# Trunk block: LRU, GLA and delta-net branches, then a squared-ReLU MLP

A Trainium2 kernel in Tile, and a series of changes to it. Each change is traced through the code, then its result is given.

The kernel runs one block on 256 tokens of width 2048: three recurrent branches, a gated merge, an output projection with normalisation, and an MLP with a second normalisation. Most weight tiles are loaded by DMA as a `Job`, split by ScalarE and VectorE into a high and a low part, and multiplied on TensorE in three products that accumulate in PSUM. `run_jobs` prepares the next job before the current job's matmuls and advances the branch generators in between through `pump`. Most large tiles share the 23 slots of tag `b4`, small ones use `t1` and `t2`, and the accumulators use four PSUM banks each of tags `mm` and `mx`. Semaphores come from the accesses to each tile, and a slot passes on once every use of its tile has ended.

## The inputs

The reference program's inputs, by name, type and shape:

~~~text
x: float32 [1, 256, 2048]
w_in: float32 [1, 2048, 15392]
lru_conv_w: float32 [1, 4, 1024]
lru_conv_b: float32 [1, 1024]
lru_wa: float32 [1, 16, 64, 64]
lru_ba: float32 [1, 1024]
lru_wi: float32 [1, 16, 64, 64]
lru_bi: float32 [1, 1024]
lru_lambda: float32 [1, 1024]
gla_wa2: float32 [1, 16, 512]
gla_ba2: float32 [1, 512]
gla_norm_g: float32 [1, 256]
dn_conv_w: float32 [1, 4, 3072]
dn_a_log: float32 [1, 8]
dn_dt_bias: float32 [1, 8]
dn_norm_g: float32 [1, 128]
w_branch: float32 [1, 3, 1024, 2048]
b_gate: float32 [1, 3, 2048]
w_out: float32 [1, 2048, 2048]
ln1_g: float32 [1, 2048]
ln1_b: float32 [1, 2048]
mlp_w1: float32 [1, 2048, 8192]
mlp_b1: float32 [1, 8192]
mlp_w2: float32 [1, 8192, 2048]
mlp_b2: float32 [1, 2048]
ln2_g: float32 [1, 2048]
ln2_b: float32 [1, 2048]
~~~

## The kernel

This version passes the check below. Parts that the changes do not touch are left out, as marked.

~~~python
from contextlib import ExitStack
import concourse.bass as bass
import concourse.tile as tile
from concourse import mybir
from concourse._compat import with_exitstack
F32 = mybir.dt.float32
F32R = mybir.dt.float32r
U32 = mybir.dt.uint32
AF = mybir.ActivationFunctionType
ALU = mybir.AluOpType
P = 128
D = 2048
T = 256
KT = D // P
NT = T // P
FF = 4 * D
W = D // 2
ALPHA = 2.0 ** 0.25
LN_EPS = 1e-5
NORM_EPS = 1e-6
GELU_C = 0.7978845608028654
C_LRU_W = 0
C_LRU_B = C_LRU_W + 32
C_LRU_BA = C_LRU_B + 8
C_LRU_BI = C_LRU_BA + 8
C_DN_W = C_LRU_BI + 8
C_BA2 = C_DN_W + 96
C_GLA_G = C_BA2 + 4
C_DN_G = C_GLA_G + 2
# ... lines 30 to 32 left out
C_DTB = C_BB1 + 16
C_SGN = C_DTB + 1
NPAR = C_SGN + 1
K_ID = 0
K_U = 128
K_SL = 256
K_GM = 384
K_M1 = 512
K_M2 = 640
K_ONE = 768
K_SCAN = 896
NCON = K_SCAN + 256
L_LAM = 0
L_ALOG = 8
NLAT = 9
R_ALR = 0
R_B = 32
R_A = 64
@with_exitstack
def trunk_kernel(ctx, tc, xw, xtok, par, lat, con, wab, wa2, wB, wV, wR, wZ, wG, wBr, wO, w1, w2, rows, bg, out):
    nc = tc.nc
    ve, sc, te, gp = nc.vector, nc.scalar, nc.tensor, nc.gpsimd
    const = ctx.enter_context(tc.tile_pool(name="const", bufs=1))
    big = ctx.enter_context(tc.tile_pool(name="big", bufs=1))
    wp = ctx.enter_context(tc.tile_pool(name="wp", bufs=3))
    b4 = ctx.enter_context(tc.tile_pool(name="b4", bufs=23))
    sm = ctx.enter_context(tc.tile_pool(name="sm", bufs=3))
    ps = ctx.enter_context(tc.tile_pool(name="ps", bufs=4, space=bass.MemoryType.PSUM))
    dr = ctx.enter_context(tc.tile_pool(name="dr", bufs=2, space=bass.MemoryType.DRAM))
    def mm_tile(name):
        return ps.tile([P, 512], F32, tag="mm", name=name)
    def mx_tile(name):
        return ps.tile([P, 512], F32, tag="mx", name=name)
    def b4_tile(name, shape, dt=F32):
        return b4.tile(shape, dt, tag="b4", name=name)
    def t2_tile(name, shape, dt=F32):
        return sm.tile(shape, dt, tag="t2", name=name, bufs=8)
    def t1_tile(name, shape, dt=F32):
        return sm.tile(shape, dt, tag="t1", name=name, bufs=7)
    def split(raw, hi, lo):
        i1 = sc.copy(hi, raw)
        i2 = ve.tensor_tensor(lo, raw, hi.bitcast(F32), ALU.subtract)
        return i1, i2
    def pairs(name):
        t = [big.tile([P, 8, 2, T], F32R, tag="xx", name=f"{name}{i}", bufs=2) for i in range(2)]
        return t, [v[:, :, 0, :] for v in t], [v[:, :, 1, :] for v in t]
    xx, xh, xl = pairs("xx")
    class Job:
        def __init__(self, src, nk, mm, evac):
            self.src, self.nk, self.mm, self.evac = src, nk, mm, evac
    def load(job):
        job.raw = wp.tile([P, job.nk, P], F32, tag="raw", name="raw")
        nc.sync.dma_start(job.raw, job.src)
    def prep(job, keep=False):
        job.hi, job.lo = [], []
        for a in range(0, job.nk, 8):
            if keep:
                hi, lo = b4_tile("hik", [P, 8, P], F32R), b4_tile("lok", [P, 8, P], F32R)
            else:
                hi = wp.tile([P, 8, P], F32R, tag="hi", name="hi")
                lo = wp.tile([P, 8, P], F32R, tag="lo", name="lo")
            split(job.raw[:, a:a + 8, :], hi, lo)
            job.hi.append(hi)
            job.lo.append(lo)
    def flat(v):
        return v.rearrange("p a t -> p (a t)")
    def mmB(acc, job, r, part, start, stop):
        hi, lo = job.hi[part], job.lo[part]
        for k in range(8):
            te.matmul(acc, lhsT=hi[:, k, :], rhs=flat(r[:, k]), start=start and k == 0, stop=False)
        for k in range(8):
            te.matmul(acc[:, :T], lhsT=lo[:, k, :], rhs=r[:, k, 0, :], start=False, stop=stop and k == 7)
    def both(acc, dst=None):
        s = dst if dst is not None else t1_tile("sum", [P, T])
        sc.copy(s, acc[:, T:])
        ve.tensor_tensor(s, acc[:, :T], s, ALU.add)
        return s
    def jobB(src, evac, r=None):
        r = r or xx
        job = Job(src, 8 * len(r), None, None)
        def mm():
            acc = mm_tile("accB")
            n = len(r)
            for i in range(n):
                mmB(acc, job, r[i], i, i == 0, i == n - 1)
            evac(acc)
        job.mm = mm
        return job
    live = []
    def pump(dve, act):
        for gen in list(live):
            while dve > 0 and act > 0:
                try:
                    c = next(gen)
                except StopIteration:
                    live.remove(gen)
                    break
                if c is None:
                    break
                dve -= c[0]
                act -= c[1]
    def finish():
        while live:
            pump(1e9, 1e9)
# ... lines 137 to 145 left out
    pt = const.tile([P, NPAR], F32, name="pt")
# ... lines 147 to 161 left out
    ct = const.tile([P, NCON], F32, name="ct")
    lt = const.tile([P, NLAT], F32, name="lt")
    wa2_sb = const.tile([16, 512], F32, name="wa2_sb")
    wab_sb = [b4_tile(f"wab{i}", [P, 8, P]) for i in range(2)]
    def load_consts():
        nc.sync.dma_start(ct, con)
        nc.sync.dma_start(lt, lat)
        nc.sync.dma_start(wa2_sb, wa2)
        ve.tensor_copy(SLr, SL)
        ve.tensor_copy(ONEr, ONE)
    def load_wab():
        for i in range(2):
            nc.sync.dma_start(wab_sb[i], wab[:, 8 * i:8 * i + 8, :])
    ident = ct[:, K_ID:K_ID + P]
    U = ct[:, K_U:K_U + P]
    SL = ct[:, K_SL:K_SL + P]
    GM = ct[:, K_GM:K_GM + P].bitcast(U32)
    M1 = ct[:, K_M1:K_M1 + P]
    M2 = ct[:, K_M2:K_M2 + P]
    ONE = ct[:, K_ONE:K_ONE + P]
    SCAN = ct[:, K_SCAN:K_SCAN + 256]
    def col(c):
        return pt[:, c:c + 1]
    SLr = const.tile([P, P], F32R, name="SLr")
    ONEr = const.tile([P, P], F32R, name="ONEr")
    eps = const.tile([P, 4], F32, name="eps")
# ... lines 188 to 191 left out
    g4 = const.tile([P, 3], F32, name="g4")
    ve.tensor_scalar(g4, pt[:, C_GLA_G:C_GLA_G + 3], 0.25, None, ALU.mult)
    zs = const.tile([P, T], F32, name="zs")
    gtok = const.tile([P, NT, 8], F32, name="gtok")
    btok = const.tile([P, NT, 8], F32, name="btok")
    egr0 = const.tile([P, 8], F32, name="egr0")
    egc1 = const.tile([P, 8], F32, name="egc1")
    negc1 = const.tile([P, 8], F32, name="negc1")
    sp8 = const.tile([P, 8], F32, name="sp8")
    gk = []
    def evac_small(acc):
        ve.tensor_scalar(zs, both(acc), col(C_DTB), col(C_SGN), ALU.add, ALU.mult)
        live.append(gen_small())
    def gen_small():
# ... lines 206 to 223 left out
        lw = sm.tile([P, 5, 8], F32, tag="lw", name="lw", bufs=1)
# ... lines 225 to 231 left out
        acol = sm.tile([P, 1], F32, tag="acol", name="acol", bufs=1)
# ... lines 233 to 286 left out
        yield (1.2, 3)
    def to_branch(src, hi, lo):
        sc.copy(hi, src)
        ve.tensor_tensor(lo, src, hi.bitcast(F32), ALU.subtract)
    def to_branch_scaled(src, g, hi, lo):
        sc.activation(hi, src, AF.Copy, scale=g)
        ve.scalar_tensor_tensor(lo, src, g, hi.bitcast(F32), ALU.mult, ALU.subtract)
    yh = {}
    yl = {}
    def y_alloc(b):
        yh[b] = [b4_tile(f"yh{b}_{i}", [P, 4, T], F32R) for i in range(2)]
        yl[b] = [b4_tile(f"yl{b}_{i}", [P, 4, T], F32R) for i in range(2)]
    lru = {}
    def conv(acc, dst, c0, bias=None):
        if bias is None:
            sc.activation(dst, acc, AF.Copy, scale=col(c0 + 3))
        else:
            sc.activation(dst, acc, AF.Identity, scale=col(c0 + 3), bias=bias)
        for s in range(1, 4):
            ve.scalar_tensor_tensor(dst[:, s:], acc[:, :T - s], col(c0 + 3 - s), dst[:, s:], ALU.mult, ALU.add)
    def evac_lru_x(k):
        def f(acc):
            if k % 4 == 0:
                lru["xc", k // 4] = b4_tile("xc", [P, 4, T])
            conv(both(acc), lru["xc", k // 4][:, k % 4, :], C_LRU_W + 4 * k, col(C_LRU_B + k))
        return f
    def evac_lru_y(k):
        def f(acc):
            if k % 4 == 0:
                lru["y", k // 4] = b4_tile("yb", [P, 4, T])
            both(acc, lru["y", k // 4][:, k % 4, :])
            if k % 4 == 3:
                live.append(gen_lru(k // 4))
        return f
    def gen_lru(hf):
        xc, yb = lru["xc", hf], lru["y", hf]
        R = b4_tile("lruR", [P, 4, T])
        I = b4_tile("lruI", [P, 4, T])
        A = b4_tile("lruA", [P, 4, T])
        H = b4_tile("lruH", [P, 4, T])
# ... lines 327 to 367 left out
    def evac_gla_q(h):
        def f(acc):
            if h == 0:
                gla["qe"] = b4_tile("qe", [P, 4, T])
            ve.scalar_tensor_tensor(gla["qe"][:, h, :], both(acc), P ** -0.5, gla["eb"][:, h, :], ALU.mult, ALU.mult)
        return f
    def evac_gla_k(h):
        def f(acc):
            if h == 0:
                gla["ke"] = b4_tile("ke", [P, 4, T])
                gla["kd"] = b4_tile("kd", [P, 4, T])
            acc = both(acc)
            ve.tensor_tensor(gla["ke"][:, h, :], acc, gla["enb"][:, h, :], ALU.mult)
            ve.tensor_tensor(gla["kd"][:, h, :], acc, gla["ekd"][:, h, :], ALU.mult)
        return f
    def silu2(acc, dst, use_act=True):
        t = t1_tile("th", [P, T])
        sc.activation(t, acc, AF.Tanh, scale=0.5)
        ve.scalar_tensor_tensor(dst, t, 1.0, acc, ALU.add, ALU.mult)
    def jobs_tok(src, nkg, rows_of, evac, nm):
        accs = []
        jobs = []
        for kg in range(nkg):
            job = Job(src[kg], 16, None, None)
            def mm(job=job, kg=kg):
                if kg == 0:
                    accs.extend(mm_tile(nm) for _ in range(NT))
                for k4 in range(4):
                    k = 4 * kg + k4
                    hi = job.hi[k4 // 2].rearrange("p k c -> p (k c)")[:, (k4 % 2) * 512:(k4 % 2) * 512 + 512]
                    lo = job.lo[k4 // 2].rearrange("p k c -> p (k c)")[:, (k4 % 2) * 512:(k4 % 2) * 512 + 512]
                    rh, rl = rows_of(k)
                    for tt in range(NT):
                        sh, sl = rh[:, tt * P:(tt + 1) * P], rl[:, tt * P:(tt + 1) * P]
                        te.matmul(accs[tt], lhsT=sh, rhs=hi, start=k == 0, stop=False)
                        te.matmul(accs[tt], lhsT=sl, rhs=hi, start=False, stop=False)
                        te.matmul(accs[tt], lhsT=sh, rhs=lo, start=False, stop=k == 4 * nkg - 1)
                if kg == nkg - 1:
                    for tt in range(NT):
                        evac(tt, accs[tt])
# ... lines 408 to 410 left out
    def x_rows(k):
        return xh[k // 8][:, k % 8, :], xl[k // 8][:, k % 8, :]
    def evac_gla_v(nh):
        def f(tt, acc):
            if nh == 0:
                gla["v", tt] = b4_tile(f"v{tt}", [P, 4, 256])
            (sc.copy if tt else ve.tensor_copy)(
                gla["v", tt].rearrange("p h c -> p (h c)")[:, nh * 512:(nh + 1) * 512], acc)
        return f
    def evac_silu(dic, nm, nh, after=None):
        def f(tt, acc):
            if nh == 0:
                dic[nm, tt] = b4_tile(nm, [P, 1024])
            t = t2_tile("th", [P, 512])
            sc.activation(t, acc, AF.Tanh, scale=0.5)
            ve.scalar_tensor_tensor(dic[nm, tt][:, nh * 512:(nh + 1) * 512], t, 1.0, acc, ALU.add, ALU.mult)
            if nh == 1 and tt == NT - 1 and after:
                live.append(after())
        return f
    def gen_gla():
        yield None
        qe, ke, kd, eb = gla["qe"], gla["ke"], gla["kd"], gla["eb"]
        ss = sm.tile([P, NT, 4], F32, tag="gss", name="gss", bufs=1)
        rs = sm.tile([P, NT, 4], F32, tag="grs", name="grs", bufs=1)
# ... lines 435 to 437 left out
        for tt in range(NT):
            p = mx_tile("p_kd")
            for h in range(4):
                te.transpose(p[:, h * P:(h + 1) * P], kd[:, h, tt * P:(tt + 1) * P], ident)
            kt[tt] = t2_tile("kdt", [P, 4, P])
            sc.copy(kt[tt].rearrange("p h c -> p (h c)"), p)
            p = mx_tile("p_att")
# ... lines 445 to 454 left out
        SS = [b4_tile(f"gS{c}", [P, 4, 256]) for c in range(3)]
        for hp in range(2):
            S = {c + 1: SS[c][:, 2 * hp:2 * hp + 2, :] for c in range(3)}
            for c in range(3):
# ... lines 459 to 464 left out
                for j in range(2):
                    h = 2 * hp + j
                    if c == 0:
                        sc.copy(S[1][:, j, :], p[:, j * T:(j + 1) * T])
                    else:
                        ve.scalar_tensor_tensor(S[c + 1][:, j, :], S[c][:, j, :],
                                                eb[:, h, 64 * c + 63:64 * c + 64], p[:, j * T:(j + 1) * T],
# ... lines 472 to 474 left out
        for hp in range(2):
            S = {c + 1: SS[c][:, 2 * hp:2 * hp + 2, :] for c in range(3)}
            for tt in range(NT):
                p = mx_tile("p_go")
                for j in range(2):
                    h = 2 * hp + j
                    ov = p[:, j * T:(j + 1) * T]
                    if tt:
                        te.matmul(ov, lhsT=att[tt][:, h, :], rhs=gla["v", tt][:, h, :], start=True, stop=False)
                    for c in (2 * tt, 2 * tt + 1):
                        r = slice(64 * (c % 2), 64 * (c % 2) + 64)
# ... lines 486 to 488 left out
                        if c:
                            te.matmul(ov[r, :], lhsT=qe[:, h, 64 * c:64 * c + 64], rhs=S[c][:, j, :],
                                      start=False, stop=True)
                if hp == 0:
                    o[tt] = b4_tile("go", [P, 4, 256])
# ... lines 494 to 519 left out
    def evac_dn(kind, h):
        def f(acc):
            k = {"q": 0, "k": 8, "v": 16}[kind] + h
            c = t1_tile("cv", [P, T])
            conv(both(acc), c, C_DN_W + 4 * k)
            if kind == "v":
                if h == 0:
                    for tt in range(NT):
                        dn["v"][tt] = b4_tile(f"dv{tt}", [P, 8, P])
                if h % 4 == 0:
                    dn["vc"] = b4_tile("vc", [P, 4, T])
                silu2(c, dn["vc"][:, h % 4, :])
                if h % 4 == 3:
                    live.append(gen_dn_v(h // 4, dn["vc"]))
            else:
                if kind == "k" and h % 2 == 0:
                    dn["qk"][h // 2] = b4_tile(f"qk{h // 2}", [P, 2, 2, T])
                silu2(c, dn["qk"][h // 2][:, h % 2, 0 if kind == "k" else 1, :])
                if kind == "q" and h % 4 == 3:
                    live.append(gen_dn_norm(h // 4))
        return f
    def gen_dn_v(g, vc):
        yield None
        for jp in range(2):
            p = mx_tile("p_v")
            for j in range(2):
                for tt in range(NT):
                    te.transpose(p[:, tt * T + j * P:tt * T + j * P + P], vc[:, 2 * jp + j, tt * P:(tt + 1) * P], ident)
            h = 4 * g + 2 * jp
            for tt in range(NT):
                sc.copy(dn["v"][tt].rearrange("p h c -> p (h c)")[:, h * P:(h + 2) * P], p[:, tt * T:(tt + 1) * T])
            yield (0, 1)
        dn["nv"] = g + 1
    def gen_dn_norm(g):
        rn = {}
        sq = {}
        for h in range(4 * g, 4 * g + 4):
            v = dn["qk"][h // 2][:, h % 2, :, :].rearrange("p a t -> p (a t)")
            s = t2_tile("sq", [P, 512])
            sq[h] = t2_tile("sqh", [P, 512], F32R), t2_tile("sql", [P, 512], F32R)
            sc.activation(s, v, AF.Square)
            split(s, *sq[h])
# ... lines 562 to 566 left out
            for j in range(2):
                p = mx_tile("p_ss")
                te.matmul(p, lhsT=ONEr, rhs=sq[h - 1 + j][0], start=True, stop=False)
                te.matmul(p, lhsT=ONEr, rhs=sq[h - 1 + j][1], start=False, stop=True)
                sc.activation(rn[h // 2][:, j, :], p, AF.Ln, bias=eps[:, 0:1])
                yield (0, .7)
# ... lines 573 to 580 left out
    def gen_dn():
        def qkv(h):
            return dn["qk"][h // 2][:, h % 2, :, :]
        ss = sm.tile([P, NT, 8], F32, tag="dss", name="dss", bufs=1)
        rs = sm.tile([P, NT, 8], F32, tag="drs", name="drs", bufs=1)
        o = {}
        quad = lambda p: p.rearrange("p (h c) -> p h c", c=P)
        for tt in range(NT):
            tok = slice(tt * P, (tt + 1) * P)
            M = b4_tile("dM", [P, 8, P])
            PT = b4_tile("dPT", [P, 8, P])
            for g in range(2):
                gu = t2_tile("gU", [P, 4, P])
                ve.tensor_tensor(gu, U.unsqueeze(1).to_broadcast([P, 4, P]),
                                 gtok[:, tt, 4 * g:4 * g + 4].unsqueeze(2).to_broadcast([P, 4, P]), ALU.mult)
                gh, gl = t2_tile("gUh", [P, 4, P], F32R), t2_tile("gUl", [P, 4, P], F32R)
                split(gu, gh, gl)
                yield (1.3, .6)
                yield None
                p = mx_tile("p_E")
                te.matmul(p, lhsT=SLr, rhs=gh.rearrange("p h c -> p (h c)"), start=True, stop=False)
                te.matmul(p, lhsT=SLr, rhs=gl.rearrange("p h c -> p (h c)"), start=False, stop=True)
                E = t2_tile("E", [P, 4, P])
                sc.activation(E.rearrange("p h c -> p (h c)"), p, AF.Exp)
                EU = t2_tile("EU", [P, 4, P])
# ... lines 606 to 619 left out
            md = dr.tile([P, 8, 32], F32, tag="md", name="md")
# ... lines 621 to 626 left out
            X = b4_tile("X", [32, 32, 32])
# ... lines 628 to 641 left out
            for src, nm in ((X, "xd"), (mb, "xtd")):
                t = dr.tile([32, 8, 4, 32], F32, tag=nm, name=nm)
# ... lines 644 to 647 left out
            DT = b4_tile("dDT", [P, 8, P])
# ... lines 649 to 657 left out
            for g in range(2):
                p = mx_tile("p_i1")
                for j in range(4):
                    te.matmul(p[:, j * P:(j + 1) * P], lhsT=M[:, 4 * g + j, :], rhs=DT[:, 4 * g + j, :],
                              start=True, stop=True)
                q1[g] = t2_tile("q1", [P, 4, P])
                ve.tensor_tensor(q1[g], quad(p), M1.unsqueeze(1).to_broadcast([P, 4, P]), ALU.mult)
                yield (.7, 0)
# ... lines 666 to 684 left out
            for g in range(2):
                p = mx_tile("p_i3")
                for j in range(4):
                    te.matmul(p[up, j * P:j * P + 64], lhsT=M[lo_, 4 * g + j, up], rhs=DT[lo_, 4 * g + j, lo_],
                              start=True, stop=True)
                q1[g] = t2_tile("q2", [P, 4, P])
                ve.tensor_copy(q1[g][up, :, lo_], quad(p)[up, :, lo_])
                yield (.4, 0)
# ... lines 693 to 704 left out
            if tt == 0:
# ... lines 706 to 713 left out
                S = b4_tile("dS", [P, 8, P])
# ... lines 715 to 736 left out
            for g in range(2):
                hs = slice(4 * g, 4 * g + 4)
                p = mx_tile("p_tv")
                for j in range(4):
                    te.matmul(p[:, j * P:(j + 1) * P], lhsT=Dt[:, 4 * g + j, :], rhs=vt[:, 4 * g + j, :],
                              start=True, stop=True)
                vn[g] = t2_tile("vn", [P, 4, P])
                ve.tensor_tensor(vn[g], quad(p), btok[:, tt, hs].unsqueeze(2).to_broadcast([P, 4, P]), ALU.mult)
                yield (.7, 0)
            yield None
            for g in range(2):
# ... lines 748 to 753 left out
                if tt == 0:
# ... lines 755 to 760 left out
                    yield (0, 1.2)
                else:
                    ve.tensor_tensor(ov, ov, p, ALU.add)
                    yield (.6, 0)
# ... lines 765 to 792 left out
    def load_bg(b, cb):
        t = sm.tile([P, 512], F32, tag="bg", name="bgrow", bufs=1)
        nc.sync.dma_start(t, bg[b:b + 1, cb * 512:(cb + 1) * 512].to_broadcast([P, 512]))
        gates["row"] = t
    def evac_gate(b, cb):
        def f(tt, acc):
            t = t2_tile("gate", [P, 512])
            ve.tensor_tensor(t, acc, gates["row"], ALU.add)
            sc.activation(t, t, AF.Tanh, scale=0.5)
            gates[tt] = t
        return f
    def evac_branch(b, cb):
        def f(tt, acc):
            if b == 0 and cb % 2 == 0:
                mg[tt, cb // 2] = b4_tile(f"mg{tt}", [P, 1024])
            m = mg[tt, cb // 2][:, (cb % 2) * 512:(cb % 2) * 512 + 512]
            t = gates.pop(tt)
            if b == 0:
                ve.scalar_tensor_tensor(m, t, 1.0, acc, ALU.add, ALU.mult)
                return
            ve.scalar_tensor_tensor(t, t, 1.0, acc, ALU.add, ALU.mult)
            gp.tensor_tensor(m, m, t, ALU.add)
            if b == 2 and tt == NT - 1:
                live.append(gen_merged(cb))
        return f
    def gen_merged(cb):
        mh.append(b4_tile(f"mh{cb}", [P, 4, T], F32R))
        ml.append(b4_tile(f"ml{cb}", [P, 4, T], F32R))
        yield None
        for kp in range(2):
            p = mx_tile("p_m")
            for a in range(2):
                c = (cb % 2) * 512 + (2 * kp + a) * P
                for tt in range(NT):
                    te.transpose(p[:, a * T + tt * P:a * T + (tt + 1) * P], mg[tt, cb // 2][:, c:c + P], ident)
            pv = p.rearrange("p (a t) -> p a t", a=2)
            hi, lo = mh[cb][:, 2 * kp:2 * kp + 2, :], ml[cb][:, 2 * kp:2 * kp + 2, :]
            sc.copy(hi, pv)
            ve.tensor_tensor(lo, pv, hi.bitcast(F32), ALU.subtract)
            yield (.7, .7)
    xt = {}
    st = {}
    def jobs_out():
        accs = {}
        jobs = []
        for cb in range(4):
            for kg in range(4):
                job = Job(wO[cb, kg], 16, None, None)
                def mm(job=job, cb=cb, kg=kg):
                    if kg == 0:
                        for tt in range(NT):
                            accs[cb, tt] = mm_tile("accO")
                    def one(k4, a, b, tt):
                        k = 4 * kg + k4
                        o = (k4 % 2) * 512
                        hi = job.hi[k4 // 2].rearrange("p k c -> p (k c)")[:, o + a:o + b]
                        lo = job.lo[k4 // 2].rearrange("p k c -> p (k c)")[:, o + a:o + b]
                        sh = mh[k // 4][:, k % 4, tt * P:(tt + 1) * P]
                        sl = ml[k // 4][:, k % 4, tt * P:(tt + 1) * P]
                        t = accs[cb, tt][:, a:b]
                        te.matmul(t, lhsT=sh, rhs=hi, start=k == 0, stop=False)
                        te.matmul(t, lhsT=sl, rhs=hi, start=False, stop=False)
                        te.matmul(t, lhsT=sh, rhs=lo, start=False, stop=k == KT - 1 and b == 512)
                    def done(a, b, tt):
                        v = xt[tt, cb // 2][:, (cb % 2) * 512 + a:(cb % 2) * 512 + b]
                        ve.scalar_tensor_tensor(v, v, ALPHA, accs[cb, tt][:, a:b], ALU.mult, ALU.add)
                        for c in range(a, b, 256):
                            ve.bn_stats(st[tt][:, 2 * cb + c // 256, :], v[:, c - a:c - a + 256])
                    if kg < 3:
                        for k4 in range(4):
                            for tt in range(NT):
                                one(k4, 0, 512, tt)
                    else:
                        for tt in range(NT):
                            for a, b in [(0, 512)]:
                                for k4 in range(4):
                                    one(k4, a, b, tt)
                                done(a, b, tt)
                job.mm = mm
                jobs.append(job)
        return jobs
    mv_ins = {}
    def norm_stats(tt):
        mv = sm.tile([P, 5], F32, tag="mv", name="mv", bufs=2)
        mv_ins[tt] = ve.bn_aggr(mv[:, 0:2], st[tt].rearrange("p a b -> p (a b)"))
        sc.activation(mv[:, 2:3], mv[:, 1:2], AF.Sqrt, bias=eps[:, 3:4])
        ve.reciprocal(mv[:, 3:4], mv[:, 2:3])
        ve.scalar_tensor_tensor(mv[:, 4:5], mv[:, 0:1], -1.0, mv[:, 3:4], ALU.mult, ALU.mult)
        return mv
    jobs = []
    evac_small(acc0[0])
    for k in range(G0 - 1):
        evac_lru_x(k)(acc0[1 + k])
# ... lines 886 to 904 left out
    def y_rows(b):
        return lambda k: (yh[b][k // 4][:, k % 4, :], yl[b][k // 4][:, k % 4, :])
    hooks = {}
    for b in range(3):
        for cb in range(4):
            hooks[len(jobs)] = lambda b=b, cb=cb: load_bg(b, cb)
            jobs += jobs_tok(wG[b, cb], 4, x_rows, evac_gate(b, cb), "accG")
            if (b, cb) == (2, 0):
                hooks[len(jobs)] = finish
            jobs += jobs_tok(wBr[b, cb], 2, y_rows(b), evac_branch(b, cb), "accY")
        if b == 0:
            for nh in range(2):
                jobs += jobs_tok(wZ[nh], 4, x_rows, evac_silu(dn, "dz", nh), "accZ")
    n_mix = len(jobs)
    jobs += jobs_out()
    def run_jobs(js, hooks=()):
        for i, job in enumerate(js):
            for nxt in js[i:i + 2]:
                if not hasattr(nxt, "raw"):
                    load(nxt)
                    getattr(nxt, "prep", lambda: prep(nxt))()
            if i in hooks:
                hooks[i]()
            job.mm()
            if job.nk == 16:
                pump(2.0, 2.2)
            else:
                pump(0.6, 1.0)
    def before_out():
        dummy = sm.tile([P, 1], F32, tag="dummy", name="dummy", bufs=1)
        sc.activation(dummy, gates["row"][:, 0:1], AF.Sqrt, scale=0.0, bias=eps[:, 3:4])
        for tt in range(NT):
            st[tt] = sm.tile([P, 8, 6], F32, tag="bn", name="bn", bufs=2)
            for i in range(2):
                xt[tt, i] = b4_tile(f"xt{tt}{i}", [P, 1024])
                nc.sync.dma_start(xt[tt, i], xtok[tt * P:(tt + 1) * P, i * 1024:(i + 1) * 1024])
    xx1, x1h, x1l = pairs("xx1")
    h = []
    def evac_h(c):
        def f(acc):
            if c % 4 == 0:
                h.append(b4_tile(f"h{c // 4}", [P, 4, T]))
            t = t1_tile("hr", [P, T])
            sc.activation(t, acc[:, T:], AF.Identity, bias=col(C_B1 + c))
            ve.tensor_tensor(t, acc[:, :T], t, ALU.add)
            ve.scalar_tensor_tensor(h[c // 4][:, c % 4, :], t, 0.0, t, ALU.max, ALU.mult)
        return f
    G = 3
    js = [jobB(w1[c], evac_h(c), xx1) for c in range(FF // P)]
    def prep_first():
        live.append(gen_first())
    def gen_first():
        for a, job in enumerate(js[:G]):
            load(job)
            job.hk, job.lk = [], []
            for i in range(2):
                n, mk = (4, t2_tile) if (a, i) == (0, 0) else (8, b4_tile)
                for c in range(8 * i, 8 * i + 8, n):
                    hi, lo = mk("hi1", [P, n, P], F32R), mk("lo1", [P, n, P], F32R)
                    split(job.raw[:, c:c + n, :], hi, lo)
                    job.hk += [hi[:, k, :] for k in range(n)]
                    job.lk += [lo[:, k, :] for k in range(n)]
                    yield (.15 * n, .12 * n)
    hooks.update({0: load_consts, 1: load_wab, n_mix: before_out, n_mix + 2: finish, n_mix + 8: prep_first,
# ... lines 969 to 972 left out
    for q in range(4):
        for tt in range(NT):
            v = xt[tt, q // 2][:, (q % 2) * 512:(q % 2) * 512 + 512]
            if q == 0:
                ve.tensor_scalar(v, v, mv[tt][:, 0:1], mv[tt][:, 3:4], ALU.subtract, ALU.mult)
            else:
                sc.activation(v, v, AF.Identity, scale=mv[tt][:, 3:4], bias=mv[tt][:, 4:5])
        for kp in range(2):
# ... lines 981 to 986 left out
            for a in range(2):
                k = 4 * q + 2 * kp + a
                t = t1_tile("x1t", [P, T])
                if k % 4 == 3:
                    sc.activation(t, p[:, a * T:(a + 1) * T], AF.Identity, scale=col(C_G1 + k), bias=col(C_BB1 + k))
                else:
                    ve.tensor_scalar(t, p[:, a * T:(a + 1) * T], col(C_G1 + k), col(C_BB1 + k), ALU.mult, ALU.add)
                i_act, i_dve = split(t, x1h[k // 8][:, k % 8, :], x1l[k // 8][:, k % 8, :])
            for a in range(2):
                k = 4 * q + 2 * kp + a
                for m in range(G):
                    hi, lo = js[m].hk[k], js[m].lk[k]
                    te.matmul(acc[m], lhsT=hi, rhs=flat(xx1[k // 8][:, k % 8]), start=k == 0, stop=False)
                    te.matmul(acc[m][:, :T], lhsT=lo, rhs=x1h[k // 8][:, k % 8, :], start=False, stop=k == KT - 1)
        if q == 1:
            load(js[G])
            with tc.issue_after(i_act.ins), tc.issue_after(i_dve.ins):
                prep(js[G])
# ... lines 1005 to 1007 left out
    def row(i, nm):
        t = []
        for j in range(2):
            r = b4_tile(f"{nm}{j}", [P, 1024])
            nc.gpsimd.dma_start(r, rows[i:i + 1, j * 1024:(j + 1) * 1024].to_broadcast([P, 1024]))
            t.append(r)
        return t
    def gen_res():
        g, b = row(0, "r_g1"), row(1, "r_b1")
        for tt in range(NT):
            for i in range(2):
                ve.tensor_tensor(xt[tt, i], xt[tt, i], g[i], ALU.mult)
                yield (1.1, 0)
                ve.tensor_tensor(xt[tt, i], xt[tt, i], b[i], ALU.add)
                yield (1.1, 0)
        b2 = row(2, "r_b2")
        for tt in range(NT):
            for i in range(2):
                ve.scalar_tensor_tensor(xt[tt, i], xt[tt, i], ALPHA, b2[i], ALU.mult, ALU.add)
                yield (1.1, 0)
    live.append(gen_res())
    NK2 = FF // P
    KPER = 2
    def prep_m2(job):
        prep(job, job.keep)
        job.h = {}
        hh, hl = t2_tile("hh", [P, KPER, T], F32R), t2_tile("hl", [P, KPER, T], F32R)
        split(h[job.k0 // 4][:, job.k0 % 4:job.k0 % 4 + KPER, :], hh, hl)
        for a in range(KPER):
            job.h[job.k0 + a] = hh[:, a, :], hl[:, a, :]
    NDEF = 3
    late = []
    def finals(tt, m):
        for i in range(2):
            for c in range(2):
                cs = slice(c * 512, (c + 1) * 512)
                v = xt[tt, i][:, cs]
                with ExitStack() as behind:
                    if (tt, i, c) == (0, 1, 1):
                        behind.enter_context(tc.issue_after(mv_ins[1].ins))
                    ve.scalar_tensor_tensor(v, v, m[:, 0:1], rb["g"][i][:, cs], ALU.subtract, ALU.mult)
                    ve.scalar_tensor_tensor(v, v, m[:, 3:4], rb["b"][i][:, cs], ALU.mult, ALU.add)
                nc.sync.dma_start(out[tt * P:(tt + 1) * P, i * 1024 + c * 512:i * 1024 + (c + 1) * 512], v)
    def jobs_m2(src, half, mk):
        accs = {}
        jobs = []
        pieces = [(0, 512), (512, 1024)]
        def done(a, b, tt):
            v = xt[tt, half][:, a:b]
            ve.tensor_tensor(v, accs[a // 512, tt][:, a % 512:a % 512 + b - a], v, ALU.add)
            for c in range(a, b, 256):
                ve.bn_stats(st[tt][:, 4 * half + c // 256, :], xt[tt, half][:, c:c + 256])
        def gen_done():
            for a, b in pieces:
                for tt in range(NT):
                    done(a, b, tt)
                    yield (1.6, 0)
        for kg in range(NK2 // KPER):
            job = Job(src[kg], 16, None, None)
            job.k0 = kg * KPER
            job.keep = half == 1 and kg >= NK2 // KPER - NDEF
            job.prep = lambda job=job: prep_m2(job)
            def mm(job=job, kg=kg):
                if kg == 0:
                    for a, b in pieces:
                        for tt in range(NT):
                            accs[a // 512, tt] = mk("accM")
                def one(kk, a, b, tt):
                    k = job.k0 + kk
                    hi = job.hi[kk].rearrange("p k c -> p (k c)")[:, a:b]
                    lo = job.lo[kk].rearrange("p k c -> p (k c)")[:, a:b]
                    sh, sl = [t[:, tt * P:(tt + 1) * P] for t in job.h[k]]
                    t = accs[a // 512, tt][:, a % 512:a % 512 + b - a]
                    te.matmul(t, lhsT=sh, rhs=hi, start=k == 0, stop=False)
                    te.matmul(t, lhsT=sl, rhs=hi, start=False, stop=False)
                    te.matmul(t, lhsT=sh, rhs=lo, start=False, stop=k == NK2 - 1 and b % 512 == 0)
                last = kg == NK2 // KPER - 1
                if job.keep:
                    for a, b in pieces:
                        for kk in range(KPER):
                            one(kk, a, b, 0)
                        if last:
                            done(a, b, 0)
                    late.append(one)
                    if last:
                        m0 = norm_stats(0)
                        for a, b in pieces:
                            for f in late:
                                for kk in range(KPER):
                                    f(kk, a, b, 1)
                            done(a, b, 1)
                        m1 = norm_stats(1)
                        finals(0, m0)
                        finals(1, m1)
                    return
                for kk in range(KPER):
                    for a, b in pieces:
                        for tt in range(NT):
                            one(kk, a, b, tt)
                if last:
                    live.append(gen_done())
            job.mm = mm
            jobs.append(job)
        return jobs
    def new_stats():
        for tt in range(NT):
            st[tt] = sm.tile([P, 8, 6], F32, tag="bn", name="bn", bufs=2)
    j2 = jobs_m2(w2[0], 0, mx_tile) + jobs_m2(w2[1], 1, mm_tile)
    n1 = len(js) - G
    run_jobs(js[G:] + j2, {n1 - 1: finish, n1: new_stats,
                           n1 + len(j2) - 9: lambda: rb.update(g=row(3, "r_g2"), b=row(4, "r_bb2"))})
def lay_out(inputs):
    import numpy as np
    f = {k: np.asarray(v) for k, v in inputs.items()}
    f = {k: v[0] for k, v in f.items()}
    z = np.zeros
    def tiles(w):
        k, n = w.shape
        return np.ascontiguousarray(w.reshape(k // P, P, n // P, P).transpose(2, 1, 0, 3))
    def blocks(w, nk, nc_):
        k, n = w.shape
        return np.ascontiguousarray(
            w.reshape(k // P // nk, nk, P, n // nc_, nc_).transpose(3, 0, 2, 1, 4)
        ).reshape(n // nc_, k // P // nk, P, 16, P)
    x = f["x"]
    w = f["w_in"]
    sizes = (1024, 1024, 512, 512, 1024, 16, 1024, 3072, 8, 8, 1024, 6144)
    cut = np.cumsum((0,) + sizes)
    (lx, ly, gq, gk, gv, alr, gr, qkv, db, da, dz, gl) = [w[:, a:b] for a, b in zip(cut[:-1], cut[1:])]
    small = z((D, P), np.float32)
    small[:, R_ALR:R_ALR + 16] = alr
    small[:, R_B:R_B + 8] = db
    small[:, R_A:R_A + 8] = da
    wB = np.concatenate([tiles(t) for t in (small, lx, ly, gq, gk, qkv)], 0)
    wG = np.stack([blocks(gl[:, b * D:(b + 1) * D], 4, 512) for b in range(3)], 0)
    wBr = np.stack([blocks(f["w_branch"][b], 4, 512) for b in range(3)], 0)
    def ch(v):
        return v.reshape(-1, P).T
    def cw(v):
        return v.reshape(4, -1, P).transpose(2, 1, 0).reshape(P, -1)
    par = z((P, NPAR), np.float32)
    def put(c, v):
        par[:, c:c + v.shape[1]] = v
    put(C_LRU_W, cw(f["lru_conv_w"]))
    put(C_LRU_B, ch(f["lru_conv_b"]))
# ... lines 1153 to 1161 left out
    par[R_A:R_A + 8, C_DTB] = f["dn_dt_bias"]
    lat = z((P, NLAT), np.float32)
    lat[:, L_LAM:L_LAM + 8] = ch(f["lru_lambda"])
    lat[R_A:R_A + 8, L_ALOG] = f["dn_a_log"]
    par[:, C_SGN] = 1.0
    par[R_A:R_A + 32, C_SGN] = -1.0
    con = z((P, NCON), np.float32)
    i = np.arange(P)
    r, c = i[:, None], i[None, :]
    con[:, K_ID:K_ID + P] = r == c
# ... lines 1172 to 1176 left out
    con[:, K_ONE:K_ONE + P] = 1.0
    con[:, K_SCAN:K_SCAN + 256] = (np.arange(256) % 64 != 0)[None, :]
    wab = z((P, 16, P), np.float32)
    for s, nm in ((0, "lru_wa"), (8, "lru_wi")):
        for b in range(16):
            o = 64 * (b % 2)
            wab[o:o + 64, s + b // 2, o:o + 64] = f[nm][b]
    rows = np.stack([f["ln1_g"], f["ln1_b"], f["mlp_b2"], f["ln2_g"], f["ln2_b"]], 0)
    return dict(
        xw=np.ascontiguousarray(np.concatenate(
            [x.T.reshape(KT, P, T).transpose(1, 0, 2)] + [wB[t] for t in range(4)], 2)),
        xtok=np.ascontiguousarray(x), par=par, lat=lat, con=con, wab=wab,
        wa2=np.ascontiguousarray(f["gla_wa2"]), wB=wB, wV=blocks(gv, 4, 512), wR=blocks(gr, 4, 512), wZ=blocks(dz, 4, 512),
        wG=wG, wBr=wBr, bg=np.ascontiguousarray(f["b_gate"]),
        wO=blocks(f["w_out"], 4, 512), w1=tiles(f["mlp_w1"]), w2=blocks(f["mlp_w2"], 2, 1024), rows=rows)
def kernel(**inputs):
    import concourse.bacc as _bacc
    from concourse.bass_utils import run_bass_kernel_spmd as _run
    nc = _bacc.Bacc("TRN2", target_bir_lowering=False, num_devices=1)
    arrays, args = {}, {}
    for name, a in lay_out(inputs).items():
        arrays[f"in_{name}_dram"] = a
        args[name] = nc.dram_tensor(f"in_{name}_dram", a.shape, mybir.dt.from_np(a.dtype), kind="ExternalInput").ap()
    args["out"] = nc.dram_tensor("out_0_dram", (T, D), F32, kind="ExternalOutput").ap()
    with tile.TileContext(nc) as tc:
        trunk_kernel(tc, **args)
    r = _run(nc, [arrays], core_ids=[0])
    return r.results[0]["out_0_dram"].reshape(1, T, D)
~~~

## The check

Each version is built for the chip and then run in the instruction-level simulator with its race detector on. The run must end, and the outputs must be finite and agree with the reference within bounds. A version can fail by a data race (a PSUM bank conflict among them), a semaphore race, a deadlock, NaN or inf, wrong values, a read of memory that it has not written, or a refusal by the build. The simulator fills memory that was never written with NaN and refuses most reads of bytes that still belong to an earlier tile. Tile gives a tile its slot at its first write; tiles of one tag take their slots in the order in which the code first writes them, while other ready work may be reordered; a deadlock over slots is found when the kernel is built.

## Change 1, to the kernel above

~~~diff
--- before.py
+++ after.py
@@ -852,7 +852,7 @@
                         t = accs[cb, tt][:, a:b]
                         te.matmul(t, lhsT=sh, rhs=hi, start=k == 0, stop=False)
                         te.matmul(t, lhsT=sl, rhs=hi, start=False, stop=False)
-                        te.matmul(t, lhsT=sh, rhs=lo, start=False, stop=k == KT - 1 and b == 512)
+                        te.matmul(t, lhsT=sh, rhs=lo, start=False, stop=k == KT - 1)
                     def done(a, b, tt):
                         v = xt[tt, cb // 2][:, (cb % 2) * 512 + a:(cb % 2) * 512 + b]
                         ve.scalar_tensor_tensor(v, v, ALPHA, accs[cb, tt][:, a:b], ALU.mult, ALU.add)
@@ -864,7 +864,7 @@
                                 one(k4, 0, 512, tt)
                     else:
                         for tt in range(NT):
-                            for a, b in [(0, 512)]:
+                            for a, b in [(0, 256), (256, 512)] if (cb, tt) == (3, 1) else [(0, 512)]:
                                 for k4 in range(4):
                                     one(k4, a, b, tt)
                                 done(a, b, tt)
@@ -1031,7 +1031,8 @@
     def prep_m2(job):
         prep(job, job.keep)
         job.h = {}
-        hh, hl = t2_tile("hh", [P, KPER, T], F32R), t2_tile("hl", [P, KPER, T], F32R)
+        mk = b4_tile if job.keep else t2_tile
+        hh, hl = mk("hh", [P, KPER, T], F32R), mk("hl", [P, KPER, T], F32R)
         split(h[job.k0 // 4][:, job.k0 % 4:job.k0 % 4 + KPER, :], hh, hl)
         for a in range(KPER):
             job.h[job.k0 + a] = hh[:, a, :], hl[:, a, :]
@@ -1080,7 +1081,7 @@
                     t = accs[a // 512, tt][:, a % 512:a % 512 + b - a]
                     te.matmul(t, lhsT=sh, rhs=hi, start=k == 0, stop=False)
                     te.matmul(t, lhsT=sl, rhs=hi, start=False, stop=False)
-                    te.matmul(t, lhsT=sh, rhs=lo, start=False, stop=k == NK2 - 1 and b % 512 == 0)
+                    te.matmul(t, lhsT=sh, rhs=lo, start=False, stop=k == NK2 - 1)
                 last = kg == NK2 // KPER - 1
                 if job.keep:
                     for a, b in pieces:
@@ -1091,7 +1092,7 @@
                     late.append(one)
                     if last:
                         m0 = norm_stats(0)
-                        for a, b in pieces:
+                        for a, b in [(0, 512), (512, 768), (768, 1024)]:
                             for f in late:
                                 for kk in range(KPER):
                                     f(kk, a, b, 1)
~~~

The change splits the last accumulation pieces of `jobs_out` and of the late loop in `jobs_m2` into 256-column halves, drops the column condition from both `stop` flags, and moves kept `hh` and `hl` to `b4`. Two things are to be checked: whether the 23 `b4` slots hold every tile live until the late matmuls, and whether each half accumulates completely before `done` reads it.

A kept job now takes six `b4` slots: two `hik`, two `lok`, `hh` and `hl`. With `NDEF = 3` the kept jobs are `kg` 29, 30 and 31. When 31 is prepared, `b4` holds four `xt`, four rows of `rb`, `h[15]` and twelve tiles of 29 and 30. The first `hik` and `lok` of 31 make 23, and its second `hik` waits.

Jobs 29 and 30 release nothing before their late matmuls over (768, 1024). These write the bank of `accs[1, 1]`, and accesses to one bank keep their traced order, so they follow the read in `done(512, 768, 1)`. That read follows job 31's matmuls over (512, 768), which need the waiting `hik`. The circle is closed.

Each half's matmuls do precede its `done`. Yet `stop` at `b` of 256 or 768 closes the bank's group before `start=False` matmuls fill the other half. `last_mm` has no observable effect on the chip, and slot assignment at build fails before any run.

Verdict: it deadlocks.

Result: the version deadlocked.

~~~text
DeadlockException: Deadlock detected!
Tile hik_13520 (needed by I-13522, InstTensorCopy from kernel.py::73) is waiting for a slot of tag 'b4' of pool 'b4' (bufs=23); all of that tag's slots are held by h15_10990, hh_13460, hh_13498, hik_13452, hik_13456, hik_13490, hik_13494, hik_13516, hl_13461, hl_13499, lok_13453, lok_13457, lok_13491, lok_13495, lok_13517, r_bb20_13270, r_bb21_13272, r_g20_13266, r_g21_13268, xt00_7360, xt01_7362, xt10_7365, xt11_7367.
If the tiles on a line above must be live at the same time, raise bufs= for their tag or give some of them another tag.
  line 1202, in kernel: with tile.TileContext(nc) as tc:
~~~

## Change 2, to the kernel above

~~~diff
--- before.py
+++ after.py
@@ -852,7 +852,7 @@
                         t = accs[cb, tt][:, a:b]
                         te.matmul(t, lhsT=sh, rhs=hi, start=k == 0, stop=False)
                         te.matmul(t, lhsT=sl, rhs=hi, start=False, stop=False)
-                        te.matmul(t, lhsT=sh, rhs=lo, start=False, stop=k == KT - 1 and b == 512)
+                        te.matmul(t, lhsT=sh, rhs=lo, start=False, stop=k == KT - 1)
                     def done(a, b, tt):
                         v = xt[tt, cb // 2][:, (cb % 2) * 512 + a:(cb % 2) * 512 + b]
                         ve.scalar_tensor_tensor(v, v, ALPHA, accs[cb, tt][:, a:b], ALU.mult, ALU.add)
@@ -1031,7 +1031,8 @@
     def prep_m2(job):
         prep(job, job.keep)
         job.h = {}
-        hh, hl = t2_tile("hh", [P, KPER, T], F32R), t2_tile("hl", [P, KPER, T], F32R)
+        mk = b4_tile if job.keep else t2_tile
+        hh, hl = mk("hh", [P, KPER, T], F32R), mk("hl", [P, KPER, T], F32R)
         split(h[job.k0 // 4][:, job.k0 % 4:job.k0 % 4 + KPER, :], hh, hl)
         for a in range(KPER):
             job.h[job.k0 + a] = hh[:, a, :], hl[:, a, :]
~~~

The change drops `b == 512` from the `stop` condition in `jobs_out` and allocates `hh` and `hl` of kept jobs from `b4` instead of `t2`. Two things are to be checked: whether `stop` falls on the last matmul into each `accs[cb, tt]` before `done` reads it, and whether the 23 `b4` slots hold the kept tiles alongside `xt`, `rb` and the remaining `h`.

Both calls of `one` in `jobs_out` pass columns 0 to 512, so the dropped test was true each time. `k` reaches 15 only at `kg` 3 and `k4` 3, and the `rhs=lo` product there is the last of 48 matmuls into `accs[cb, tt]`. `done(a, b, tt)` is traced behind it and reads that tile, so the flag stands where the sum is complete.

A kept job now takes six `b4` slots. When `kg` 31 is prepared, four `xt`, four rows of `rb`, `h[15]`, twelve tiles of jobs 29 and 30, and the first `hik` and `lok` of 31 fill all 23; its second `hik` waits.

The late matmuls of 29 and 30 write `accs[0, 1]` and `accs[1, 1]`, two separate banks. In each bank they follow only matmuls of jobs up to 30, for `done(0, 512, 1)` reads the other bank than the piece (512, 1024) writes. Their operands exist, so they are ready and may go ahead of job 31. The `tt` 0 matmuls of 29 and 30 are traced before job 31's and do not wait for it either. Together they end the uses of twelve slots, and job 31 needs four more.

Verdict: it passes the check.

Result: the version passed the check.

## Change 3, on top of change 2

~~~diff
--- before.py
+++ after.py
@@ -1092,7 +1092,7 @@
                     late.append(one)
                     if last:
                         m0 = norm_stats(0)
-                        for a, b in pieces:
+                        for a, b in [(0, 512), (512, 768), (768, 1024)]:
                             for f in late:
                                 for kk in range(KPER):
                                     f(kk, a, b, 1)
~~~

The change splits the second 512-column piece of the late loop in `jobs_m2` into two 256-column pieces, each followed by its own `done`. Two things are to be checked: whether `accs[1, 1]` may be read and further accumulated with the `stop` values that `one` gives for `b` of 768 and 1024, and whether the three `done` calls fill `xt[1, half]` and `st[1]` exactly once per column.

`one` gives `stop` only when `b % 512 == 0`. At `b` 768 the remainder is 256, so `done(512, 768, 1)` reads `accs[1, 1]` in an open group; at 1024 the group closes. The skill's page "PSUM — Partial Sum Buffer" allows a synchronised read of a partial sum in the middle of a group, so the chip permits this.

The three `done` calls cover columns 0:512, 512:768 and 768:1024 of `xt[1, 1]`, and `bn_stats` fills entries 4 to 7 of `st[1]` once each. That place holds.

In the version it starts from, kept jobs 29, 30 and 31 take six `b4` slots each. Four `xt`, four `rb` rows, `h[15]`, twelve tiles of 29 and 30 and two of 31 make 23, so 31's second `hik` waits. Jobs 29 and 30 keep theirs for (768, 1024). Those matmuls share a bank with the read in `done(512, 768, 1)` and follow it; that read follows job 31's matmuls, which need the `hik`. Slots are assigned at build, so this deadlock precedes any read.

Verdict: it deadlocks.

Result: the version deadlocked.

~~~text
DeadlockException: Deadlock detected!
Tile hik_13507 (needed by I-13509, InstTensorCopy from kernel.py::73) is waiting for a slot of tag 'b4' of pool 'b4' (bufs=23); all of that tag's slots are held by h15_10977, hh_13447, hh_13485, hik_13439, hik_13443, hik_13477, hik_13481, hik_13503, hl_13448, hl_13486, lok_13440, lok_13444, lok_13478, lok_13482, lok_13504, r_bb20_13257, r_bb21_13259, r_g20_13253, r_g21_13255, xt00_7360, xt01_7362, xt10_7365, xt11_7367.
If the tiles on a line above must be live at the same time, raise bufs= for their tag or give some of them another tag.
  line 1202, in kernel: with tile.TileContext(nc) as tc:
~~~
